# A change to a kernel

A Trainium2 kernel in raw Bass. Each change is traced through the code before it is run; then its result is given, and at the end why.

## The inputs

From the reference program:

~~~python
D_MODEL = 1024
BATCH = 1
SEQ = 1024
DEPTH = 2
DEC_BATCH = 8
DEC_SEQ = 4
PAST_LEN = 2048
PAGE_SIZE = 128
N_META = 16
D_CONV = D_MODEL // 2
CONV_W = 3
HEAD_DIM = 64
N_HEADS = (D_MODEL // 2) // HEAD_DIM
N_KV = 2
GROUP = N_HEADS // N_KV
WINDOW = 128
BLOCK = 128
Q_DIM = N_HEADS * HEAD_DIM
KV_DIM = N_KV * HEAD_DIM
POOL_WINDOWS = (2, 4, 8, 16)
N_POOL_GROUPS = len(POOL_WINDOWS)
POOL_GROUP_DIM = D_MODEL // N_POOL_GROUPS
POOL_MAX = 16
D_FF = 4 * D_MODEL
EPS = 1e-6
NEG = -1e30
N_EVEN = (DEPTH + 1) // 2
N_ODD = DEPTH // 2
D_IN_EVEN = 3 * D_CONV + Q_DIM + 2 * KV_DIM
D_MIX_EVEN = D_CONV + Q_DIM
SPLITS = (D_CONV, 2 * D_CONV, 3 * D_CONV, 3 * D_CONV + Q_DIM, 3 * D_CONV + Q_DIM + KV_DIM)
kernel_name = 'hybrid_conv_swa_pool_decoder'
_drawn_inputs = setup_inputs
def setup_inputs(seed: int = 0) -> dict:
    key = jax.random.key(seed)
    ks = jax.random.split(key, 20)
    f32 = jnp.float32
    def nrm(k, shape, scale):
        return jax.random.normal(k, shape, f32) * scale
    win_rows = min(WINDOW, PAST_LEN)
    return {
        'x_prompt': nrm(ks[0], (BATCH, SEQ, D_MODEL), 1.0),
        'x_sample': nrm(ks[1], (DEC_BATCH, DEC_SEQ, D_MODEL), 1.0),
        'state_conv': nrm(ks[2], (N_EVEN, DEC_BATCH, CONV_W - 1, D_CONV), 1.0),
        'cache_k_win': nrm(ks[3], (N_EVEN, DEC_BATCH, win_rows, N_KV, HEAD_DIM), 1.0),
        'cache_v_win': nrm(ks[4], (N_EVEN, DEC_BATCH, win_rows, N_KV, HEAD_DIM), 1.0),
        'state_pool': nrm(ks[5], (N_ODD, DEC_BATCH, POOL_MAX - 1, D_MODEL), 1.0),
        'meta_tokens': nrm(ks[6], (N_META, D_MODEL), 1.0),
        'norm_mix': 1.0 + nrm(ks[7], (DEPTH, D_MODEL), 0.02),
        'norm_mlp': 1.0 + nrm(ks[8], (DEPTH, D_MODEL), 0.02),
        'w_in_even': nrm(ks[9], (N_EVEN, D_MODEL, D_IN_EVEN), D_MODEL ** -0.5),
        'conv_w': nrm(ks[10], (N_EVEN, CONV_W, D_CONV), CONV_W ** -0.5),
        'q_norm': 1.0 + nrm(ks[11], (N_EVEN, HEAD_DIM), 0.02),
        'k_norm': 1.0 + nrm(ks[12], (N_EVEN, HEAD_DIM), 0.02),
        'attn_sinks': nrm(ks[13], (N_EVEN, N_HEADS), 0.5),
        'w_out_even': nrm(ks[14], (N_EVEN, D_MIX_EVEN, D_MODEL), D_MIX_EVEN ** -0.5),
        'w_pool': nrm(ks[15], (N_ODD, N_POOL_GROUPS, POOL_GROUP_DIM, POOL_GROUP_DIM), POOL_GROUP_DIM ** -0.5),
        'pool_scale': 1.0 + nrm(ks[16], (N_ODD, D_MODEL), 0.1),
        'w_up': nrm(ks[17], (DEPTH, D_MODEL, D_FF), D_MODEL ** -0.5),
        'w_down': nrm(ks[18], (DEPTH, D_FF, D_MODEL), D_FF ** -0.5),
    }
def setup_inputs(seed=0):
    import zlib
    import numpy as np
    out = dict(_drawn_inputs(seed))
    spreads = {}
    factors = {'norm_mlp': 2.687, 'q_norm': 8.0, 'k_norm': 3.144, 'attn_sinks': 64.0, 'pool_scale': 5.679}
    for name, (base, spread) in spreads.items():
        noise = np.random.default_rng([zlib.crc32(name.encode()), seed]).standard_normal(out[name].shape)
        drawn = base * np.exp(spread * noise) if base else spread * noise
        out[name] = __import__('jax').numpy.asarray(drawn.astype(out[name].dtype))
    for name, factor in factors.items():
        out[name] = (out[name] * factor).astype(out[name].dtype)
    return out
~~~

## The kernel

This version passes the check below. Parts that the changes do not touch are left out, as marked.

~~~python
from contextlib import ExitStack
import numpy as np
import concourse.bass as bass
from concourse import mybir
F32 = mybir.dt.float32
F32R = mybir.dt.float32r
ALU = mybir.AluOpType
ACT = mybir.ActivationFunctionType
AX_X = mybir.AxisListType.X
P = 128
D = 1024
KC = D // P
SEQ, N_META, NB_S, T_S = 1024, 16, 8, 4
NS = NB_S * T_S
NPR = N_META + SEQ
NT = NPR + NS
DH, N_HEADS, N_KV = 64, 8, 2
W = 128
# ... lines 19 to 27 left out
W_OUT, W_MLP0 = 18, 26
M_OUT, M_MLP0, M_POOL = 54, 110, 110
# ... lines 30 to 32 left out
N_HALF, N_SAMPLE_HALF = 18, 2
# ... lines 34 to 38 left out
UNITS, UPS = 32, 16
TOK0 = (0, N_META)
NP = ((NT - 0) // 4, (NT - N_META) // 4)
HALF_COLS = 2 * NP[0]
(A11, A12, S2, S1, S3, S4, A22) = range(7)
(B11, B21, T2, T1, T3, B22, T4) = range(7)
STORED = (B11, B22, T1, T3, T2, B21, T4)
R_SLOTS = 7
N_POOL_BLOCKS = 4
TILE_STARTS = ((16, 120, 224, 328, 432, 536), (536, 643, 750, 857, 964, NT))
TILES = [(h[i], h[i + 1]) for h in TILE_STARTS for i in range(5)]
BAND_W = 108
# ... lines 51 to 56 stand in the diff
def order(U):
# ... lines 58 to 70 stand in the diff
def operand_set(U):
    v = U % UNITS
    return 5 * (U // UNITS) + (0 if v < UPS else 1 + (v - UPS) // 4)
# ... lines 74 to 77 left out
def last_output(w):
    if w < W_OUT:
        return 9 * (w // 3) + 6 + w % 3
    half, s = divmod(w - W_OUT, 4)
    return M_OUT + 24 * half + (16, 24)[half] + 2 * s + 1
# ... lines 83 to 113 left out
R_NMIX, R_NMLP, R_CONV, R_Q, R_K, R_ALL = 0, 16, 32, 44, 45, 46
def trunk_kernel(nc, ins, outs):
# ... lines 116 to 119 left out
    with ctx:
        def sem(name):
            return ctx.enter_context(nc.semaphore(name))
# ... lines 123 to 183 left out
        b_hi, b_lo, b_full, b_spare = {}, {}, {}, {}
# ... lines 185 to 189 left out
        ring, misc_at = place("ring", [P, R_SLOTS, 2, 512], F32R, ring_at)
# ... lines 191 to 223 left out
        acc_x = [ctx.enter_context(nc.psum_tensor(f"out{i}", [P, 2, 512], F32)) for i in range(2)]
        acc_z = ctx.enter_context(nc.psum_tensor("scores", [P, 2, 512], F32))
        acc_y = ctx.enter_context(nc.psum_tensor("turned", [P, 2, 512], F32))
        out_bank = [acc_x[i // 2][:, i % 2, :] for i in range(4)]
        acc_w = [acc_z, acc_y]
# ... lines 229 to 242 left out
        out_ready, out_freed = sem("out_ready"), sem("out_freed")
# ... lines 244 to 262 left out
        states_seen, states_added = sem("states_seen"), sem("states_added")
        pool_act_hi, pool_act = sem("pool_act_hi"), sem("pool_act")
        scale_in, pool_scaled, tail_scaled = sem("scale_in"), sem("pool_scaled"), sem("tail_scaled")
        z_ready, win_added = sem("z_ready"), sem("win_added")
        pool_tail_ready, pool_tail_stored = sem("pool_tail_ready"), sem("pool_tail_stored")
        wide_in, sums_made = [sem(f"wide_in{u}") for u in range(2)], sem("sums_made")
        left_hi, left_ready = sem("left_hi"), sem("left_ready")
        products = sem("products")
        acc_read = [sem(f"acc_read{q}") for q in range(7)]
        h11_made, h11_stored = [[sem(f"h11_{w}{u}") for u in range(2)] for w in ("made", "stored")]
        h22_made, h22_stored = [[sem(f"h22_{w}{u}") for u in range(2)] for w in ("made", "stored")]
        ts_made, ts_stored = [[sem(f"ts_{w}{u}") for u in range(2)] for w in ("made", "stored")]
        h21_made, h21_stored = [[sem(f"h21_{w}{u}") for u in range(2)] for w in ("made", "stored")]
        t4_made, t4_stored = [[sem(f"t4_{w}{u}") for u in range(2)] for w in ("made", "stored")]
        right_in = [sem(f"right_in{r}") for r in range(7)]
        right_hi = [sem(f"right_hi{r}") for r in range(7)]
        right_lo = [sem(f"right_lo{r}") for r in range(7)]
        x_kept, x_back = sem("x_kept"), sem("x_back")
# ... lines 281 to 286 stand in the diff
        h_dram = nc.dram_tensor("h_dram", (7, P, UPS, HALF_COLS), F32, kind="Internal").ap()
        x_keep = nc.dram_tensor("x_keep", (P, 4, NT), F32, kind="Internal").ap()
        def gain(n, c):
            row = (R_NMIX, R_NMLP, R_NMIX + KC, R_NMLP + KC)[n] + c
            return prm[:, row:row + 1]
        def half(h):
            n, kv = divmod(h, 2)
            q0 = 0 if n == 0 else N_META + W * (n - 1)
# ... lines 295 to 302 left out
        def sum_view(q, U):
            w = wide[U % 2]
            view = w if is_up(U) else w[:, :, :].rearrange("p (a b) n -> p b a n", b=2)
            def block(i, k):
                chunks = view[:, 4 * k:4 * k + 4] if is_up(U) else view[:, k]
                return chunks[:, :, P * i:P * (i + 1)]
            return {A11: block(0, 0), A12: block(0, 1), "A21": block(1, 0), A22: block(1, 1)}[q]
        def cells(t, n, part):
            return t[:, ring_slot(n), part, :].rearrange("p (k n) -> p k n", k=4)
        def left_source(U, q):
            if q == S1:
                return cells(ring_full, block_no(U, S1), 1)
            return sum_view({S2: A11, S3: "A21", S4: A12}[q] if q in (S2, S3, S4) else q, U)
        def pool_block(g):
            return wide[0][:, 2 * g:2 * g + 2, :]
# ... lines 318 to 324 stand in the diff
            return xT[:, 2 * j + i, t0:t0 + 2 * NP[L]].rearrange("p (a n) -> p a n", a=2)
        def acc_view(q, U):
            bank = acc_w[U % 2] if q in (1, 3, 5) else acc_x[U % 2]
            return bank[:, :, 0:NP[U // UNITS]]
        def hid_view(d, U):
            return hid[:, U % 2, d, 0:2 * NP[U // UNITS]].rearrange("p (a n) -> p a n", a=2)
        def keep_view(t, U):
            return t[U % 2][:, :, 0:NP[U // UNITS]]
# ... lines 333 to 339 stand in the diff
                    return b_full[B22]
                return b_full[T2] if p == 2 else b_spare[T3]
            return {B11: b_full[T1], B21: b_full[T4], B22: b_spare[T4]}[r]
# ... lines 343 to 372 left out
        def piece_cols(n, p):
            c0, c1 = NORM_PIECES[n][p]
            t0 = NORM_PIECES[n][0 if p < 2 else 2][0]
            return c0, c1, c0 - t0, c1 - t0
        block = ctx.enter_context(nc.Block())
        @block.sync
        def _(sp):
# ... lines 380 to 401 left out
            def load_wide(U):
                L, v = divmod(U, UNITS)
                if v < UPS:
                    src = w_up[L][:, 256 * v:256 * (v + 1)]
                else:
                    g, j = divmod(v - UPS, 4)
                    src = w_down[L][D * g:D * (g + 1), 256 * j:256 * (j + 1)]
                sp.dma_start(wide[U % 2][:, :, :], src.rearrange("(k p) n -> p k n", p=P)).then_inc(wide_in[U % 2], 16)
# ... lines 410 to 412 left out
            def store_hidden(U, b0, b1, d, ready, stored):
                sp.wait_ge(ready[U % 2], pairs_before(U) + 1)
                n = 2 * NP[U // UNITS]
                sp.dma_start(h_dram[d:d + b1 - b0, :, U % UNITS, 0:n].rearrange("d p n -> p d n"), hid[:, U % 2, b0:b1, 0:n])\
                    .then_inc(stored[U % 2], 16)
# ... lines 418 to 429 left out
            def next_wide(U):
                sp.wait_ge(left_ready, block_no(U, last_left(U)) + 1)
                if U + 2 < 2 * UNITS:
                    load_wide(U + 2)
# ... lines 434 to 439 stand in the diff
                    load_right(a, B11)
                store_hidden(a, 0, 1, STORED.index(B11), h11_made, h11_stored)
# ... lines 442 to 464 left out
            def down_pair(a):
# ... lines 466 to 483 left out
                if a % UNITS == UPS:
                    wait_stored(UPS // 2 * (a // UNITS + 1))
                    sp.dma_start(xT[:, 4:8, TOK0[a // UNITS]:NT], x_keep[:, :, TOK0[a // UNITS]:NT]).then_inc(x_back, 16)
                if last:
# ... lines 488 to 494 stand in the diff
            sp.wait_ge(w_lo_done, W_MLP0)
            load_wide(0)
            sp.wait_ge(out_freed, M_OUT + 24)
# ... lines 498 to 518 left out
            sp.wait_ge(x_kept, 16 * 8)
            sp.wait_ge(pool_tail_stored, 16)
            for a in range(UNITS, 2 * UNITS - 4, 2):
# ... lines 522 to 534 stand in the diff
            sp.wait_ge(stored_sp, 16 * 10)
        @block.gpsimd
        def _(pool):
# ... lines 538 to 615 left out
        def _(pe):
            def product(out, lhs, rhs, first, last, resumed=False):
                skip = resumed
                nc.tensor.matmul(out, lhs[0], rhs[0], start=first, stop=False, skip_group_check=skip)
                nc.tensor.matmul(out, lhs[0], rhs[1], start=False, stop=False, skip_group_check=skip)
                return nc.tensor.matmul(out, lhs[1], rhs[0], start=False, stop=last, skip_group_check=skip)
# ... lines 622 to 655 left out
            def stats(n, p):
                k = stat_no(n, p)
                c0, c1 = NORM_PIECES[n][p]
                out, mean = acc_y[:, k % 2, 0:c1 - c0], const[:, C_MEAN:C_MEAN + P]
                pe.wait_ge(sum_begun, begun_no(n, p) + 1)
                pe.wait_ge(added, added_at(add_no(n, p) + (4 if p == 3 else 6)))
                if k >= 2:
                    pe.wait_ge(log_made, k - 1)
                ins_ = nc.tensor.matmul(out, mean, rs[:, c0:c1], start=True, stop=p < 3)
                if p == 3:
                    for i in (5, 6):
                        pe.wait_ge(squared, add_no(n, p) + i + 1)
                        ins_ = nc.tensor.matmul(out, mean, square_view(n, add_no(n, p) + i, c1 - c0), start=False, stop=i == 6)
                ins_.then_inc(mean_made, 1)
# ... lines 670 to 835 left out
            def one_product(U, q, midway=None):
                L, n = U // UNITS, block_no(U, q)
# ... lines 838 to 847 left out
                elif q == 1:
                    if U >= 2:
                        pe.wait_ge(acc_read[5], U - 1)
                    if U == UNITS:
                        pe.wait_ge(states_added, 1)
# ... lines 853 to 859 stand in the diff
                    if q == T2 and U % UNITS < 2 and piece:
                        pe.wait_ge(right_lo[T2], hi_count(T2, U))
                    if piece and midway:
                        midway()
                    cols = slice(NP[L] * piece, NP[L] * (piece + 1))
                    for k in range(4):
                        lhs = [ring[:, slot, part, P * k:P * (k + 1)] for part in range(2)]
                        rhs = [b_hi[q][:, k, cols], b_lo[q][:, k, cols]]
# ... lines 868 to 874 stand in the diff
                    if a == UNITS and t == 1:
                        stats(3, 3)
# ... lines 877 to 977 left out
        def _(act):
# ... lines 979 to 1123 left out
            def scale_chunk(n, p, c):
                c0, c1, x0, x1 = piece_cols(n, p)
                dst = b_spare[T4 if c >= 4 else T1]
                nc.scalar.activation(dst[:, c % 4, x0:x1], xT[:, c, c0:c1], ACT.Copy, scale=gain(n, c)).then_inc(x_scaled, 1)
            def pair_square(a, t):
# ... lines 1129 to 1135 stand in the diff
                    nc.scalar.activation(rs[:, HALF_COLS * l:HALF_COLS * (l + 1)], src, ACT.Square).then_inc(sum_begun, 1)
                    return
                if k >= add_no(2, 0) + 2:
                    act.wait_ge(added, added_at(k - 2))
                nc.scalar.activation(square_view(2, k, HALF_COLS), src, ACT.Square).then_inc(squared, 1)
            def rsqrt(n, p):
                k = stat_no(n, p)
                c0, c1 = NORM_PIECES[n][p]
                act.wait_ge(mean_made, k + 1)
                nc.scalar.activation(rs[:, c0:c1], acc_y[:, k % 2, 0:c1 - c0], ACT.Ln,
                                     bias=prm[:, R_ALL:R_ALL + 1]).then_inc(log_made, 1)
                act.wait_ge(log_made, k + 1)
                nc.scalar.activation(rs[:, c0:c1], rs[:, c0:c1], ACT.Exp, scale=-0.5).then_inc(rs_made, 1)
            def left_hi_part(U, q):
                n = block_no(U, q)
                if q in (A11, A12, A22):
                    act.wait_ge(wide_in[U % 2], 16 * wide_no(U))
                else:
                    act.wait_ge(sums_made, sum_no(U, q) + 1)
                if n >= R_SLOTS:
                    act.wait_ge(products, n - R_SLOTS + 1)
                else:
                    act.wait_ge(out_ready, last_output(W_OUT + 4 + (ring_slot(n) + 2) % 4) + 1)
                nc.scalar.activation(cells(ring, n, 0), left_source(U, q), ACT.Copy).then_inc(left_hi, 1)
# ... lines 1160 to 1170 left out
            def first_right_hi(r, U, p=None):
                L = U // UNITS
                n = 2 * NP[L]
                if r in (B11, B21):
                    act.wait_ge(xn_made, 8 * L + 2 * p + (1, 2)[r])
# ... lines 1176 to 1209 stand in the diff
                nc.scalar.activation(keep_view(keep_2, U), acc_view(2, U), ACT.Copy).then_inc(acc_read[2], 1)
            def keep_fourth(U):
                act.wait_ge(products, block_no(U, 3) + 1)
                act.wait_ge(acc_read[1], U + 1)
                nc.scalar.activation(keep_view(keep_1, U), acc_view(3, U), ACT.Copy).then_inc(acc_read[3], 1)
            def hidden21(U):
# ... lines 1216 to 1218 left out
                if pairs_before(U):
                    act.wait_ge(t4_stored[U % 2], 16 * pairs_before(U))
                dst = hid_view(3, U)
                nc.scalar.activation(dst, acc_view(6, U), ACT.Relu).then_inc(acc_read[6], 1)
# ... lines 1223 to 1229 stand in the diff
                act.wait_ge(act_step, act_steps[0])
                nc.scalar.activation(dst, dst, ACT.Square).then_inc(made[U % 2], 1)
            def up_reads(a, t):
# ... lines 1233 to 1260 left out
            def next_lefts(a, t):
# ... lines 1262 to 1269 left out
                if t == 8:
                    left_hi_part(a + 3, A11)
                if t == 9:
# ... lines 1273 to 1278 stand in the diff
                if L:
                    rsqrt(n, 3)
                    first_right_hi(T2, a, 2)
# ... lines 1282 to 1335 left out
            def pool_act_hi_part(h, c):
                c0 = HALF_AT[h]
                U = UNITS - 4 + c // 2
# ... lines 1339 to 1345 stand in the diff
                for c in range(KC):
                    act.wait_ge(out_freed, M_OUT + 24 + 8 * p + c + 1)
                    square_chunk(1, p, c)
# ... lines 1349 to 1359 left out
                    if p == 3:
                        if c < 2:
# ... lines 1362 to 1378 stand in the diff
                k = stat_no(2, h)
                act.wait_ge(mean_made, k + 1)
# ... lines 1381 to 1462 left out
        def _(dve):
            steps = [0]
            def then(ins_):
                ins_.then_inc(dve_step, 1)
                steps[0] += 1
                dve.wait_ge(dve_step, steps[0])
            def f32(t):
                return t.bitcast(F32)
# ... lines 1471 to 1613 left out
            def conv(s):
# ... lines 1615 to 1630 left out
                elif part == 1:
# ... lines 1632 to 1636 left out
                    for tap in range(3):
                        row = R_CONV + 4 * tap + j
                        wt = prm[:, row:row + 1]
                        for sl, samples in parts:
# ... lines 1641 to 1644 left out
                            else:
                                ins_ = nc.vector.scalar_tensor_tensor(out=y, in0=src, scalar=wt, in1=y, op0=ALU.mult,
# ... lines 1647 to 1697 left out
            def normed(n, p, high):
                c0, c1, x0, x1 = piece_cols(n, p)
                dve.wait_ge(rs_made, stat_no(n, p) + 1)
                dst = (b_full if p < 2 else b_spare)[T4 if high else T1]
                if p >= 2:
                    dve.wait_ge(x_scaled, 16 * (n // 2) + 8 * (p - 2) + 4 * high + 4)
                    part = dst[:, :, x0:x1]
                    nc.vector.tensor_tensor(part, part, rs[:, c0:c1].unsqueeze(1).to_broadcast([P, 4, c1 - c0]), ALU.mult)\
                        .then_inc(xn_made, 1)
                    return
                for k in range(4):
                    c = 4 * high + k
                    ins_ = nc.vector.scalar_tensor_tensor(out=dst[:, k, x0:x1], in0=xT[:, c, c0:c1], scalar=gain(n, c),
                                                          in1=rs[:, c0:c1], op0=ALU.mult, op1=ALU.mult)
                ins_.then_inc(xn_made, 1)
# ... lines 1713 to 1730 left out
            def sums(U):
                sum_of(U, S1)
                sum_of(U, S3)
                sum_of(U, S2)
            def left_lo_part(U, q):
                n = block_no(U, q)
                dve.wait_ge(left_hi, n + 1)
                nc.vector.tensor_tensor(cells(ring, n, 1), left_source(U, q), f32(cells(ring, n, 0)), ALU.subtract)\
                    .then_inc(left_ready, 1)
# ... lines 1740 to 1750 left out
            def right_lo_part(r, U, src=None):
                n = 2 * NP[U // UNITS]
                src = b_full[r] if src is None else src
                dve.wait_ge(right_hi[r], hi_count(r, U))
                nc.vector.tensor_tensor(b_lo[r][:, :, 0:n], src[:, :, 0:n], f32(b_hi[r][:, :, 0:n]), ALU.subtract)\
                    .then_inc(right_lo[r], 1)
# ... lines 1757 to 1768 left out
            def first_rights(U, p, t):
                L = U // UNITS
                x0, x1 = piece_cols((1, 3)[L], p)[2:]
                t1, t4 = (b_full[r][:, :, x0:x1] for r in (T1, T4))
                b12, b22 = (b_spare[r][:, :, x0:x1] for r in (T1, T4))
                t2, t3 = raw_right(T2, U, p)[:, :, x0:x1], b_full[T3][:, :, x0:x1]
# ... lines 1775 to 1778 left out
                elif t == T2:
                    dve.wait_ge(xn_made, 8 * L + 2 * p + 2)
                    dve.wait_ge(out_ready, (M_MLP0 if p == 3 else M_OUT + 24, map_output(9, 1) + 1)[L])
                    nc.vector.tensor_tensor(t2, b22, t1, ALU.subtract).then_inc(first_t2, 1)
                elif t == T3:
# ... lines 1784 to 1796 stand in the diff
                    dve.wait_ge(ts_stored[u], 16 * pairs_before(U))
                h = hid_view(0, U)
                nc.vector.tensor_tensor(h, acc_view(1, U), keep_view(keep_1, U), ALU.add).then_inc(acc_read[1], 1)
# ... lines 1800 to 1804 left out
            def hidden22(U):
# ... lines 1806 to 1808 left out
                if pairs_before(U):
                    dve.wait_ge(t4_made[u], pairs_before(U))
                h = hid_view(2, U)
# ... lines 1812 to 1824 stand in the diff
                then(nc.vector.scalar_tensor_tensor(out=h12, in0=h12, scalar=0.0, in1=h12, op0=ALU.max, op1=ALU.mult))
                dve.wait_ge(h11_stored[u], 16 * (pairs_before(U) + 1))
                dve.wait_ge(h22_made[u], pairs_before(U) + 1)
# ... lines 1828 to 1831 left out
            def last_right(U):
# ... lines 1833 to 1835 left out
                dve.wait_ge(ts_made[u], pairs_before(U) + 1)
                t2, t4 = hid_view(2, U), hid_view(3, U)
                nc.vector.tensor_tensor(t4, t4, t2, ALU.subtract).then_inc(t4_made[u], 1)
# ... lines 1839 to 1845 stand in the diff
            def up_reads(a, t):
                q, u = divmod(t, 2)
                if q == 1:
# ... lines 1849 to 1876 left out
            def next_lefts(a, t):
# ... lines 1878 to 1890 left out
                if t == 10:
                    left_lo_part(a + 2, A12)
                if t == 11:
# ... lines 1894 to 1899 stand in the diff
                if L:
                    left_lo_part(b, A12)
# ... lines 1902 to 1944 left out
                if L:
                    first_rights(a, 2, T4)
                    first_rights(a, 3, T4)
# ... lines 1948 to 1954 stand in the diff
                left_lo_part(a, A22)
                left_lo_part(b, A22)
# ... lines 1957 to 1992 left out
            for p in range(4):
                for oc in range(KC):
# ... lines 1995 to 2002 left out
                    if p == 3:
                        if oc == 0:
# ... lines 2005 to 2017 stand in the diff
                a, b = TILES[i]
                for half_ in range(2):
# ... lines 2020 to 2104 left out
~~~

## The check

Each version is built for the chip and then run in the instruction-level simulator with its race detector on. The run must end, and the outputs must be finite and agree with the reference within bounds. A version can fail by a data race, a semaphore race, a deadlock, NaN or inf, wrong values, a read of memory that it has not written, or a refusal by the build. The simulator fills memory that was never written with NaN and refuses most reads of bytes that still belong to an earlier tile.

## Change 1, to the kernel above

~~~diff
--- before.py
+++ after.py
@@ -51,6 +51,8 @@
 HALF_AT, HALF_IN = (1, 521), (535, 551)
 NORM_PIECES = {1: PIECES_OUT, 3: ((16, 328), (328, 544), (544, 857), (857, NT))}
 PIECE_TILES = (3, 6, 8, 10)
+PLAIN = (0,)
+PLAIN_LEFTS = 9
 ORDER, LAST_ORDER = (0, 1, 2, 3, 4, 5, 6), (0, 1, 2, 3, 4, 6, 5)
 def is_up(U):
     return U % UNITS < UPS
@@ -58,13 +60,21 @@
     return LAST_ORDER if U // 2 == UNITS // 2 - 1 else ORDER
 def last_left(U):
     return order(U)[6]
+def is_plain(U):
+    return U % UNITS < 2 and U // UNITS in PLAIN
+def plain_before(U):
+    return sum(1 for L in PLAIN if U // 2 > UNITS // 2 * L)
+def pair_start(U):
+    return 14 * (U // 2) - (14 - PLAIN_LEFTS) * plain_before(U) + (N_POOL_BLOCKS if U >= UNITS else 0)
 def block_no(U, q):
-    return 14 * (U // 2) + 2 * order(U).index(q) + U % 2 + (N_POOL_BLOCKS if U >= UNITS else 0)
+    return pair_start(U) + 2 * order(U).index(q) + U % 2
+def plain_no(U, q):
+    return pair_start(U) + (8 if q == "A11 again" else 4 * (U % 2) + (A11, A12, "A21", A22).index(q))
 def ring_slot(n):
     return (n + 2) % R_SLOTS
 def first_use(U):
     v = U % UNITS
-    return v < 2 or v >= UPS and v % 4 < 2
+    return v < (4 if U // UNITS in PLAIN else 2) or v >= UPS and v % 4 < 2
 def last_use(U):
     v = U % UNITS
     return UPS - 2 <= v < UPS or v >= UPS and v % 4 >= 2 and v < UNITS - 2
@@ -281,6 +291,9 @@
         sum_begun, squared, added = sem("sum_begun"), sem("squared"), sem("added")
         mean_made, log_made, rs_made = sem("mean_made"), sem("log_made"), sem("rs_made")
         x_scaled, xn_made = sem("x_scaled"), sem("xn_made")
+        opened, combined = sem("opened"), sem("combined")
+        b12_hi, b12_lo = sem("b12_hi"), sem("b12_lo")
+        h12_made = [sem(f"h12_made{u}") for u in range(2)]
         first_t2, first_t3, first_t4 = sem("first_t2"), sem("first_t3"), sem("first_t4")
         dve_step = sem("dve_step")
         act_step = sem("act_step")
@@ -318,7 +331,7 @@
         def wide_no(U):
             return U // 2 + 1 + (1 if U >= UNITS and U % 2 == 0 else 0)
         def sum_no(U, q):
-            return 8 * (U // 2) + (6 + U % 2 if q == S4 else 3 * (U % 2) + {S1: 0, S3: 1, S2: 2}[q])
+            return 8 * (U // 2 - plain_before(U)) + (6 + U % 2 if q == S4 else 3 * (U % 2) + {S1: 0, S3: 1, S2: 2}[q])
         def quadrant(U, i, l):
             L, j = U // UNITS, (U % UNITS) % 4
             t0 = TOK0[L] + 2 * NP[L] * l
@@ -333,7 +346,14 @@
         def pairs_before(U):
             return (UPS * (U // UNITS) + min(U % UNITS, UPS)) // 2
         def hi_count(r, U):
-            return operand_set(U) + 1 + ((1 + U // UNITS) if r in (B11, B21, T2) else 0)
+            halved = [(B11, B21, B22) if L in PLAIN else (B11, B21, T2) for L in range(U // UNITS + 1)]
+            return operand_set(U) + 1 + sum(r in rs_ for rs_ in halved)
+        def read_no(q, U):
+            return U + 1 - (2 * plain_before(U) if q in (0, 2, 4) else 0)
+        def plain_count(L):
+            return PLAIN.index(L)
+        def combos_before(L):
+            return 2 * sum(l not in PLAIN for l in range(L))
         def raw_right(r, U, p=None):
             if r == T2:
                 if U // UNITS:
@@ -434,6 +454,20 @@
             def store_t4(U):
                 for u in range(2):
                     store_hidden(U + u, 3, 4, STORED.index(T4), t4_made, t4_stored)
+            def plain_pair(a):
+                b = a + 1
+                if a:
+                    sp.wait_ge(x_kept, 128)
+                for U in (a, b):
+                    store_hidden(U, 0, 1, STORED.index(B11), h11_made, h11_stored)
+                    store_hidden(U, 3, 4, STORED.index(B21), h21_made, h21_stored)
+                for U, q in ((b, A22), (a, "A11 again")):
+                    sp.wait_ge(left_ready, plain_no(U, q) + 1)
+                    load_wide(U + 2)
+                store_hidden(a, 2, 3, STORED.index(B22), h22_made, h22_stored)
+                store_hidden(b, 2, 3, STORED.index(B22), h22_made, h22_stored)
+                store_hidden(a, 0, 3, STORED.index(T1), ts_made, ts_stored)
+                store_hidden(b, 0, 3, STORED.index(T1), ts_made, ts_stored)
             def up_pair(a):
                 b, last = a + 1, last_use(a)
                 if last:
@@ -488,7 +522,9 @@
                     for r in (T1, T3, B22, T4):
                         load_right(a, r)
             def pair(a):
-                if is_up(a):
+                if is_plain(a):
+                    plain_pair(a)
+                elif is_up(a):
                     up_pair(a)
                 else:
                     down_pair(a)
@@ -522,13 +558,13 @@
                 pair(a)
             pair(2 * UNITS - 4)
             for q in (1, 4, 5, 6):
-                sp.wait_ge(acc_read[q], 2 * UNITS - 2)
+                sp.wait_ge(acc_read[q], read_no(q, 2 * UNITS - 3))
             for j in range(2):
                 sp.dma_start(outs["y_cols"][:, 2 * j:2 * j + 2, :], xT[:, 2 * j:2 * j + 2, N_META:NT]).then_inc(stored_sp, 16)
             pair(2 * UNITS - 2)
             for q, i, l in ((1, 0, 0), (4, 1, 1), (5, 0, 1), (6, 1, 0)):
                 for j in range(2, 4):
-                    sp.wait_ge(acc_read[q], 2 * UNITS - 3 + j)
+                    sp.wait_ge(acc_read[q], read_no(q, 2 * UNITS - 4 + j))
                     t0 = 2 * NP[1] * l
                     sp.dma_start(outs["y_cols"][:, 2 * j + i, t0:t0 + 2 * NP[1]],
                                  xT[:, 2 * j + i, N_META + t0:N_META + t0 + 2 * NP[1]]).then_inc(stored_sp, 16)
@@ -853,7 +889,7 @@
                     if U % UNITS == 1:
                         pe.wait_ge(log_made, (4, 10)[L])
                 else:
-                    pe.wait_ge(acc_read[q - 2], U + 1)
+                    pe.wait_ge(acc_read[q - 2], read_no(q - 2, U))
                 out = acc_view(q, U)
                 slot = ring_slot(n)
                 for piece in range(2):
@@ -868,7 +904,57 @@
                         begin = k == 0 and q in (0, 1, 3)
                         ins_ = product(out[:, piece, :], lhs, rhs, begin, k == 3, q not in (0, 1, 3))
                 ins_.then_inc(products, 1)
+            def plain_product(U, q, r, out, begin, midway=None):
+                L, slot = U // UNITS, ring_slot(plain_no(U, q))
+                pe.wait_ge(left_ready, plain_no(U, q) + 1)
+                if q == A11 and r == B11 and L:
+                    pe.wait_ge(win_added, 18 + 2 * (U % 2))
+                for piece in range(2):
+                    if q == A11 and r == B11 and L == 0:
+                        pe.wait_ge(out_freed, M_MLP0 - 2 * (U % 2) - 1 + piece)
+                    if r == "B12":
+                        pe.wait_ge(b12_lo, 2 * plain_count(L) + 1 + piece)
+                    else:
+                        pe.wait_ge(right_lo[r], hi_count(r, U) - 1 + piece)
+                    if piece and midway:
+                        midway()
+                    cols = slice(NP[L] * piece, NP[L] * (piece + 1))
+                    at_ = T3 if r == "B12" else r
+                    for k in range(4):
+                        lhs = [ring[:, slot, part, P * k:P * (k + 1)] for part in range(2)]
+                        rhs = [b_hi[at_][:, k, cols], b_lo[at_][:, k, cols]]
+                        ins_ = product(out[:, piece, 0:NP[L]], lhs, rhs, begin and k == 0, k == 3, not begin)
+                return ins_
+            def plain_pair(a):
+                b, L = a + 1, a // UNITS
+                for U in (a, b):
+                    x, w = acc_x[U % 2], acc_w[U % 2]
+                    ins_ = plain_product(U, A11, B11, x, True, (lambda: stats(*((3, 2) if a else (1, 3)))) if U == a else None)
+                    if U == a:
+                        ins_.then_inc(products, 1)
+                    plain_product(U, A12, B21, x, False).then_inc(opened, 1)
+                    if U == UNITS:
+                        pe.wait_ge(states_added, 1)
+                    if U == b:
+                        pe.wait_ge(log_made, (4, 10)[L])
+                    plain_product(U, "A21", B11, w, True)
+                    plain_product(U, A22, B21, w, False).then_inc(opened, 1)
+                pe.wait_ge(acc_read[1], read_no(1, a))
+                plain_product(a, A12, B22, acc_x[0], True).then_inc(products, 1)
+                pe.wait_ge(acc_read[3], read_no(3, a))
+                plain_product(a, "A21", "B12", acc_w[0], True).then_inc(products, 1)
+                plain_product(a, A22, B22, acc_w[0], False).then_inc(products, 1)
+                plain_product(a, "A11 again", "B12", acc_x[0], False).then_inc(opened, 1)
+                pe.wait_ge(acc_read[1], read_no(1, b))
+                plain_product(b, A11, "B12", acc_x[1], True).then_inc(products, 1)
+                pe.wait_ge(acc_read[3], read_no(3, b))
+                plain_product(b, "A21", "B12", acc_w[1], True)
+                plain_product(b, A12, B22, acc_x[1], False).then_inc(products, 2)
+                plain_product(b, A22, B22, acc_w[1], False).then_inc(products, 2)
             def pair(a):
+                if is_plain(a):
+                    plain_pair(a)
+                    return
                 for t in range(14):
                     one_product(a + t % 2, order(a)[t // 2],
                                 (lambda: stats(*((3, 2) if a else (1, 3)))) if a % UNITS == t == 0 else None)
@@ -1129,7 +1215,7 @@
                 q = [q for q in order(a) if q in (1, 4, 5, 6)][t // 2]
                 i, l = {1: (0, 0), 4: (1, 1), 5: (0, 1), 6: (1, 0)}[q]
                 U = a + t % 2
-                act.wait_ge(acc_read[q], U + 1)
+                act.wait_ge(acc_read[q], read_no(q, U))
                 src = xT[:, 2 * (U % 4) + i, HALF_COLS * l:HALF_COLS * (l + 1)]
                 k = pair_square_no(a, t)[1]
                 if k is None:
@@ -1176,34 +1262,34 @@
                     x0, x1 = piece_cols((1, 3)[L], p)[2:]
                     src, cols = raw_right(r, U), slice(x0, x1)
                 elif r == T2:
-                    act.wait_ge(first_t2, 2 * L + p - 1)
+                    act.wait_ge(first_t2, combos_before(L) + p - 1)
                     x0, x1 = piece_cols((1, 3)[L], p)[2:]
                     src, cols = raw_right(T2, U, p), slice(x0, x1)
                 elif r == T1:
-                    act.wait_ge(first_t2, 2 * L + 2)
-                    act.wait_ge(first_t3, 2 * L + 2)
+                    act.wait_ge(first_t2, combos_before(L) + 2)
+                    act.wait_ge(first_t3, combos_before(L) + 2)
                     src, cols = b_full[T1], slice(0, n)
                 elif r == T3:
                     act.wait_ge(right_lo[T2], hi_count(T2, U))
-                    act.wait_ge(*((first_t3, 4) if L else (first_t4, 2)))
+                    act.wait_ge(*((first_t3, combos_before(L) + 2) if L else (first_t4, 2)))
                     src, cols = b_full[T3], slice(0, n)
                 elif r == B22:
                     act.wait_ge(xn_made, 8 * L + 8)
                     src, cols = raw_right(B22, U), slice(0, n)
                 else:
-                    act.wait_ge(right_lo[B22], operand_set(U) + 1)
+                    act.wait_ge(right_lo[B22], hi_count(B22, U))
                     src, cols = b_full[T4], slice(0, n)
                 nc.scalar.activation(b_hi[r][:, :, cols], src[:, :, cols], ACT.Copy).then_inc(right_hi[r], 1)
             def keep_first(U):
                 act.wait_ge(products, block_no(U, 0) + 1)
                 if U % UNITS < 2:
                     act.wait_ge(mean_made, (4, 10)[U // UNITS])
-                if U >= 2:
-                    act.wait_ge(acc_read[4], U - 1)
+                if U >= 2 and not is_plain(U - 2):
+                    act.wait_ge(acc_read[4], read_no(4, U - 2))
                 nc.scalar.activation(keep_view(keep_1, U), acc_view(0, U), ACT.Copy).then_inc(acc_read[0], 1)
             def keep_sum(U):
                 act.wait_ge(products, block_no(U, 2) + 1)
-                if U % UNITS < 2:
+                if U % UNITS < 2 or is_plain(U - 2):
                     act.wait_ge(xn_made, 8 * (U // UNITS + 1))
                 if U >= 2:
                     act.wait_ge(acc_read[5], U - 1)
@@ -1223,7 +1309,7 @@
                 act.wait_ge(acc_read[6], U + 1)
                 nc.scalar.activation(dst, dst, ACT.Square).then_inc(h21_made[U % 2], 1)
             def hidden_square(U, d, read, made):
-                act.wait_ge(acc_read[read], U + 1)
+                act.wait_ge(acc_read[read], read_no(read, U))
                 dst = hid_view(d, U)
                 nc.scalar.activation(dst, dst, ACT.Relu).then_inc(act_step, 1)
                 act_steps[0] += 1
@@ -1273,6 +1359,79 @@
                     left_hi_part(a + 2, A12)
                 if t == 10:
                     left_hi_part(a + 3, A12)
+            def plain_left_hi(U, q):
+                n = plain_no(U, q)
+                if q != "A11 again":
+                    act.wait_ge(wide_in[U % 2], 16 * wide_no(U))
+                if n >= R_SLOTS:
+                    act.wait_ge(products, n - R_SLOTS + 1)
+                else:
+                    act.wait_ge(out_ready, last_output(W_OUT + 4 + (ring_slot(n) + 2) % 4) + 1)
+                nc.scalar.activation(cells(ring, n, 0), sum_view(A11 if q == "A11 again" else q, U), ACT.Copy).then_inc(left_hi, 1)
+            def plain_right_hi(r, L, p):
+                x0, x1 = piece_cols((1, 3)[L], p)[2:]
+                if L == 0:
+                    act.wait_ge(out_ready, M_MLP0)
+                act.wait_ge(xn_made, 8 * L + 2 * p + (2 if r == B22 else 1))
+                src, done = (b_spare[T4], right_hi[B22]) if r == B22 else (b_spare[T1], b12_hi)
+                nc.scalar.activation(b_hi[B22 if r == B22 else T3][:, :, x0:x1], src[:, :, x0:x1], ACT.Copy).then_inc(done, 1)
+            def plain_combined_hi(r, a):
+                L = a // UNITS
+                n = 2 * NP[L]
+                done = 4 * plain_count(L)
+                if r == T2:
+                    act.wait_ge(combined, done + 2)
+                elif r == T4:
+                    act.wait_ge(combined, done + 4)
+                elif r == T3:
+                    act.wait_ge(combined, done + 4)
+                    act.wait_ge(products, plain_no(a, A11) + 7)
+                else:
+                    act.wait_ge(right_lo[T3], hi_count(T3, a))
+                src = b_spare[T1] if r == T3 else b_full[r]
+                nc.scalar.activation(b_hi[r][:, :, 0:n], src[:, :, 0:n], ACT.Copy).then_inc(right_hi[r], 1)
+            def plain_hidden(U, d, ready, q, made):
+                act.wait_ge(*ready)
+                act.wait_ge(x_kept, 64 * (U // UNITS + 1))
+                act.wait_ge(xn_made, 8 * (U // UNITS) + 4)
+                if pairs_before(U):
+                    act.wait_ge(ts_stored[U % 2], 16 * pairs_before(U))
+                    act.wait_ge(t4_stored[U % 2], 16 * pairs_before(U))
+                dst = hid_view(d, U)
+                bank = (acc_w if q in (3, 5) else acc_x)[U % 2][:, :, 0:NP[U // UNITS]]
+                nc.scalar.activation(dst, bank, ACT.Relu).then_inc(acc_read[q], 1)
+                act.wait_ge(acc_read[q], read_no(q, U))
+                nc.scalar.activation(dst, dst, ACT.Square).then_inc(made[U % 2], 1)
+            def plain_pair(a):
+                b, L = a + 1, a // UNITS
+                n0, seen = plain_no(a, A11), 5 * plain_count(L)
+                plain_left_hi(a, A22)
+                plain_left_hi(b, A11)
+                rsqrt(1, 3)
+                plain_right_hi(B22, L, 2)
+                plain_right_hi("B12", L, 2)
+                plain_left_hi(b, A12)
+                plain_left_hi(b, "A21")
+                plain_hidden(a, 0, (opened, seen + 1), 1, h11_made)
+                plain_left_hi(b, A22)
+                plain_right_hi(B22, L, 3)
+                plain_right_hi("B12", L, 3)
+                plain_hidden(a, 3, (opened, seen + 2), 3, h21_made)
+                plain_hidden(b, 0, (opened, seen + 3), 1, h11_made)
+                plain_combined_hi(T2, a)
+                plain_hidden(b, 3, (opened, seen + 4), 3, h21_made)
+                plain_combined_hi(T4, a)
+                plain_left_hi(a, "A11 again")
+                left_hi_part(a + 2, A11)
+                plain_hidden(a, 2, (products, n0 + 4), 5, h22_made)
+                left_hi_part(a + 3, A11)
+                plain_hidden(a, 1, (opened, seen + 5), 6, h12_made)
+                left_hi_part(a + 2, A12)
+                plain_hidden(b, 1, (products, n0 + 7), 6, h12_made)
+                plain_combined_hi(T3, a)
+                left_hi_part(a + 3, A12)
+                plain_hidden(b, 2, (products, n0 + 9), 5, h22_made)
+                plain_combined_hi(T1, a)
             def first_pair(a):
                 b, L = a + 1, a // UNITS
                 n = (1, 3)[L]
@@ -1339,7 +1498,8 @@
                 act.wait_ge(products, (block_no(UNITS - 1, B21), block_no(UNITS - 1, last_left(UNITS - 1)))[h] + 1)
                 act.wait_ge(acc_read[6 if c % 2 else 1], U + 1)
                 if h:
-                    act.wait_ge(acc_read[4 if c % 2 else 5], U + 1)
+                    q = 4 if c % 2 else 5
+                    act.wait_ge(acc_read[q], read_no(q, U))
                 nc.scalar.activation(p_hi[h][:, c, :], xT[:, c, c0:c0 + HALF_IN[h]], ACT.Copy, scale=gain(2, c))\
                     .then_inc(pool_act_hi, 1)
             for p in range(4):
@@ -1362,17 +1522,13 @@
                             scale_chunk(1, 2, c + 6)
                         if c == 0:
                             first_right_hi(B21, 0, 1)
-                        if c == 2:
-                            left_hi_part(0, A11)
-                        if c == 4:
-                            left_hi_part(1, A11)
-                        if c == 6:
-                            left_hi_part(0, A12)
+                        if c in (2, 4, 6):
+                            plain_left_hi(0, (A11, A12, "A21")[c // 2 - 1])
                         if c >= 2:
                             scale_chunk(1, 3, c - 2)
             scale_chunk(1, 3, 6)
             scale_chunk(1, 3, 7)
-            first_pair(0)
+            plain_pair(0)
             for a in range(2, UNITS, 2):
                 pair(a)
             def row_rsqrt(h):
@@ -1784,13 +1940,13 @@
                     dve.wait_ge(out_ready, (M_MLP0, M_POOL + 40)[L])
                     nc.vector.tensor_tensor(t3, b22, b12, ALU.subtract).then_inc(first_t3, 1)
                 else:
-                    dve.wait_ge(first_t2, 2 * L + p - 1)
+                    dve.wait_ge(first_t2, combos_before(L) + p - 1)
                     dve.wait_ge(right_lo[B21], hi_count(B21, U))
                     nc.vector.tensor_tensor(t4, t4, t2, ALU.subtract).then_inc(first_t4, 1)
             def hidden11(U):
                 u = U % 2
                 dve.wait_ge(products, block_no(U, 1) + 1)
-                dve.wait_ge(acc_read[0], U + 1)
+                dve.wait_ge(acc_read[0], read_no(0, U))
                 if U % UNITS < 2:
                     dve.wait_ge(x_kept, 64 * (U // UNITS + 1))
                 if pairs_before(U):
@@ -1812,13 +1968,13 @@
                 nc.vector.tensor_tensor(h, acc_view(4, U), keep_view(keep_1, U), ALU.add).then_inc(acc_read[4], 1)
                 if U % UNITS < 2:
                     return
-                dve.wait_ge(acc_read[4], U + 1)
+                dve.wait_ge(acc_read[4], read_no(4, U))
                 nc.vector.scalar_tensor_tensor(out=h, in0=h, scalar=0.0, in1=h, op0=ALU.max, op1=ALU.mult)\
                     .then_inc(h22_made[u], 1)
             def hidden12(U):
                 u = U % 2
                 dve.wait_ge(products, block_no(U, 5) + 1)
-                dve.wait_ge(acc_read[2], U + 1)
+                dve.wait_ge(acc_read[2], read_no(2, U))
                 h11, h12, h22 = (hid_view(d, U) for d in range(3))
                 nc.vector.tensor_tensor(h12, acc_view(5, U), keep_view(keep_2, U), ALU.add).then_inc(acc_read[5], 1)
                 dve.wait_ge(acc_read[5], U + 1)
@@ -1839,7 +1995,8 @@
             def add_product(U, q):
                 dve.wait_ge(products, block_no(U, q) + 1)
                 if q in (1, 4, 5):
-                    dve.wait_ge(acc_read[{1: 0, 4: 3, 5: 2}[q]], U + 1)
+                    q0 = {1: 0, 4: 3, 5: 2}[q]
+                    dve.wait_ge(acc_read[q0], read_no(q0, U))
                 i, l = ((0, 0), (0, 0), (0, 1), (1, 1), (1, 1), (0, 1), (1, 0))[q]
                 x = quadrant(U, i, l)
                 nc.vector.tensor_tensor(x, acc_view(q, U), x, ALU.add).then_inc(acc_read[q], 1)
@@ -1894,6 +2051,91 @@
                     left_lo_part(a + 3, A12)
                 if t == 13:
                     sums(a + 2)
+            def plain_left_lo(U, q):
+                n = plain_no(U, q)
+                dve.wait_ge(left_hi, n + 1)
+                nc.vector.tensor_tensor(cells(ring, n, 1), sum_view(A11 if q == "A11 again" else q, U), f32(cells(ring, n, 0)),
+                                        ALU.subtract).then_inc(left_ready, 1)
+            def plain_right_lo(r, a, p):
+                L = a // UNITS
+                x0, x1 = piece_cols((1, 3)[L], p)[2:]
+                if r == B22:
+                    dve.wait_ge(right_hi[B22], hi_count(B22, a) - (3 - p))
+                    src, done = b_spare[T4], right_lo[B22]
+                else:
+                    dve.wait_ge(b12_hi, 2 * plain_count(L) + p - 1)
+                    src, done = b_spare[T1], b12_lo
+                at_ = B22 if r == B22 else T3
+                nc.vector.tensor_tensor(b_lo[at_][:, :, x0:x1], src[:, :, x0:x1], f32(b_hi[at_][:, :, x0:x1]), ALU.subtract)\
+                    .then_inc(done, 1)
+            def plain_combined(r, a):
+                L = a // UNITS
+                n, done = 2 * NP[L], 4 * plain_count(L)
+                t1, t2, t4 = (b_full[r_][:, :, 0:n] for r_ in (T1, T2, T4))
+                b12, b22 = (b_spare[r_][:, :, 0:n] for r_ in (T1, T4))
+                if r == T1:
+                    dve.wait_ge(xn_made, 8 * L + 8)
+                    dve.wait_ge(right_lo[B11], hi_count(B11, a))
+                    nc.vector.tensor_tensor(t1, b12, t1, ALU.subtract).then_inc(combined, 1)
+                elif r == T2:
+                    dve.wait_ge(combined, done + 1)
+                    nc.vector.tensor_tensor(t2, b22, t1, ALU.subtract).then_inc(combined, 1)
+                elif r == T4:
+                    dve.wait_ge(combined, done + 2)
+                    dve.wait_ge(right_lo[B21], hi_count(B21, a))
+                    nc.vector.tensor_tensor(t4, t4, t2, ALU.subtract).then_inc(combined, 1)
+                else:
+                    dve.wait_ge(b12_lo, 2 * plain_count(L) + 2)
+                    dve.wait_ge(right_lo[B22], hi_count(B22, a))
+                    nc.vector.tensor_tensor(b12, b22, b12, ALU.subtract).then_inc(combined, 1)
+            def plain_combined_lo(r, a):
+                L = a // UNITS
+                if r == T2:
+                    dve.wait_ge(combined, 4 * plain_count(L) + 3)
+                right_lo_part(r, a, b_spare[T1] if r == T3 else None)
+            def plain_products_of(U):
+                u = U % 2
+                h11, h12, h22 = (hid_view(d, U) for d in range(3))
+                made = pairs_before(U) + 1
+                dve.wait_ge(h12_made[u], plain_count(U // UNITS) + 1)
+                dve.wait_ge(h11_stored[u], 16 * made)
+                then(nc.vector.tensor_tensor(h11, h12, h11, ALU.subtract))
+                dve.wait_ge(h22_made[u], made)
+                nc.vector.tensor_tensor(h12, h22, h12, ALU.subtract)
+                dve.wait_ge(h22_stored[u], 16 * made)
+                nc.vector.tensor_tensor(h22, h22, h11, ALU.subtract).then_inc(ts_made[u], 1)
+            def plain_pair(a):
+                b, L = a + 1, a // UNITS
+                n = (1, 3)[L]
+                plain_left_lo(a, A22)
+                normed(n, 2, 0)
+                normed(n, 2, 1)
+                plain_left_lo(b, A11)
+                plain_right_lo(B22, a, 2)
+                plain_right_lo("B12", a, 2)
+                normed(n, 3, 0)
+                normed(n, 3, 1)
+                plain_left_lo(b, A12)
+                plain_left_lo(b, "A21")
+                plain_left_lo(b, A22)
+                plain_right_lo(B22, a, 3)
+                plain_right_lo("B12", a, 3)
+                plain_combined(T1, a)
+                plain_combined(T2, a)
+                plain_combined(T4, a)
+                plain_combined(T3, a)
+                plain_combined_lo(T2, a)
+                plain_left_lo(a, "A11 again")
+                plain_combined_lo(T4, a)
+                left_lo_part(a + 2, A11)
+                left_lo_part(a + 3, A11)
+                left_lo_part(a + 2, A12)
+                plain_products_of(a)
+                plain_combined_lo(T3, a)
+                left_lo_part(a + 3, A12)
+                plain_combined_lo(T1, a)
+                sums(a + 2)
+                plain_products_of(b)
             def first_pair(a):
                 b, L = a + 1, a // UNITS
                 n = (1, 3)[L]
@@ -1948,7 +2190,7 @@
                 right_lo_part(T3, a)
                 left_lo_part(a, S3)
                 left_lo_part(b, S3)
-                dve.wait_ge(first_t4, 2 * L + 2)
+                dve.wait_ge(first_t4, combos_before(L) + 2)
                 right_lo_part(B22, a, b_spare[T4])
                 left_lo_part(a, S4)
                 left_lo_part(b, S4)
@@ -2005,13 +2247,9 @@
                             first_right_lo(B11, 0, 1)
                         if oc == 1:
                             first_right_lo(B21, 0, 1)
-                        if oc == 3:
-                            left_lo_part(0, A11)
-                        if oc == 4:
-                            left_lo_part(1, A11)
-                        if oc == 5:
-                            normed(1, 2, 0)
-            first_pair(0)
+                        if oc in (3, 5, 7):
+                            plain_left_lo(0, (A11, A12, "A21")[oc // 2 - 1])
+            plain_pair(0)
             for a in range(2, UNITS, 2):
                 pair(a)
             def add_windows(i):
~~~

### Trace

1. Hunks in order.
- `PLAIN`, `PLAIN_LEFTS`, `pair_start`, `plain_no`, `block_no`: ring numbering. Units 0 and 1 now use 9 left blocks.
- `first_use`: units 2 and 3 of layer 0 also count.
- New semaphores: `opened`, `combined`, `b12_hi`, `b12_lo`, two `h12_made`.
- `sum_no`, `hi_count`, `read_no`, `combos_before`: counts.
- Sync: `plain_pair` stores `hid` and loads `wide` for 2 and 3. The final waits use `read_no`.
- Tensor: `plain_product`, `plain_pair` over `acc_x` and `acc_w`.
- Scalar: `plain_*` functions, `keep_*` waits, three early left blocks.
- Vector: `plain_*` functions, early left lows, `normed(1, 2, 0)` moved.

2. Ring numbering. Unit 0 has A11, A12, A21, A22 as 0 to 3, unit 1 has 4 to 7, "A11 again" is 8. `pair_start(2)` = 14 - 5 = 9. Scalar writes 0,1,2 in the p == 3 loop, then 3,4,5,6,7,8, then `left_hi_part` 9 (U2 A11), 10 (U3 A11), 11, 12. Vector's lows follow the same order. The counters `left_hi` and `left_ready` match block numbers.

3. Does `products` free a slot too soon? The increments:
- 1 after A11*B11 of a. That frees block 0, whose B12 product uses block 8.
- 2 after A12*B22, 3 after A21*B12, 4 after A22*B22. These are the last uses of blocks 1 to 3.
- "A11 again" increments only `opened`.
- 5 after b's A11*B12. Then +2 gives 7, after b's A21*B12 and A12*B22, and +2 gives 9.
Blocks 4 to 8 are finished at those values. Block 7 waits for 1, block 8 for 2, block 9 for 3, block 12 for 6 and is met by 7. The Trainium skill's TensorE page states that matmuls complete in program order, so the grouped increments hold.

4. First ring fill. Block 0 is in slot 2 and waits `out_ready` 104. Block 1 waits 106, block 2 waits 108. Scalar reaches them at c = 2, 4, 6, after `out_freed` 105, 107, 109. Vector wants them at oc = 3, 5, 7. At oc = 7 the scalar side needs only outputs through oc = 6, so no cycle appears.

5. PSUM starts. U0 waits `out_freed` 109 and 110, U1 waits 107 and 108. With four output banks, outputs 108 and 109 sit in banks 0 and 1 (`acc_x[0]`), outputs 106 and 107 in banks 2 and 3. For `acc_y`, used by `stats`, unit b waits `log_made` 4 before A21*B11. Each piece is its own bank, and `start` is set only at k == 0 of the opening product, so the second product accumulates. C11 and C21 are read before reuse: `acc_read[1]` and `acc_read[3]` at 1 for a and 2 for b.

6. Which matrix reaches which hidden block? `block(i, k)` has i as output half. `acc_x` gets A11*B11+A12*B21 = h11, `acc_w` gets h21. The second round has `acc_w[0]` = A21*B12+A22*B22 = h22, read at `products` 4. `acc_x[0]` = A12*B22+A11*B12 = h12, read at `opened` 5. For b, h12 is read at 7 and h22 at 9. `opened` counts 1,2 for a, 3,4 for b, 5 last. The values agree.

7. Count of `acc_read`. Plain units increment 1, 3, 5, 6 once each and 0, 2, 4 never. `read_no` subtracts 2 for those three from U = 2 onward. `hidden11(2)` wants `acc_read[0]` 1, which `keep_first(2)` gives. `keep_first(32)` wants `acc_read[4]` 31 - 2 = 29, the total through unit 30. The final waits give 60 for q 4 and 62 for the others after unit 61. The waits of q == 1 on `acc_read[5]` at U - 1 still name the last reader of `acc_w`.

8. Right counts. B22 is now written in two pieces in layer 0: `hi_count(B22, 0)` = 2. At U = 32, `operand_set` is 5 and layer 0 made 2 + 4 = 6, so the single write makes 7, and `hi_count` gives 5 + 1 + 1 = 7. T2: layer 0 makes 1 + 4 = 5, layer 1 adds two, 7 = 5 + 1 + 1. B11: 2 + 4 + 2 = 8 = 6 + 2. All match.

9. Is B12, parked in `b_hi[T3]` and `b_lo[T3]`, overwritten while in use? `plain_combined_hi(T3, a)` waits `products` 7. All four B12 products are issued before the increment to 7. The low part follows `right_hi[T3]`. Closed by `act.wait_ge(products, plain_no(a, A11) + 7)`.

10. The raw sources. The old waits of the T1 and T4 branches (readers of `b_spare[T1]` and `b_spare[T4]` finished) suggest that the spares lie over the split operands of the same name. `b_spare[T4]` is last read by T3's combination, and T4's high part waits `combined` 4. `b_spare[T1]` then holds T3 until `right_lo[T3]`, for which T1's high part waits. In-place T1 = B12 - B11 waits `right_lo[B11]`. T4 = B21 - T2 waits `right_lo[B21]`. T3 over B12 follows `b12_lo` 2, which implies `b12_hi` 2. T2 now fills all of `b_full[T2]`, where before its second piece went to `b_spare[T3]`. The placement lines are left out. This write comes after `out_ready` 110 and `xn_made` 8, so output-phase data and norm data there would be dead.

11. Does `hid` clobber live x? Its 2 * 4 * 536 words equal four chunks of 1072, which fits an overlay of `xT[:, 4:8]`. `plain_hidden` waits `x_kept` 64 and `xn_made` 4, covering the store and the last vector reads.

12. Hidden combinations. T1 = h12 - h11 waits `h11_stored`, and `then` waits for its completion. T3 = h22 - h12 overwrites h12, which has no store. T2 = h22 - T1 waits `h22_stored`. The middle write of h12 has no increment of its own: is it covered by `ts_made`? The skill calls VectorE strict FIFO, and its DRAIN holds the next op until the pipe is empty, so the later increment covers it. The store of d 0..3 goes to indices 2,3,4 = T1,T3,T2, in the right order. B21 goes from d 3 to index 5. The T4 store and `last_right` for units 0 and 1 must come in the next pair; those lines are left out.

13. Deadlock walk. Scalar's `rsqrt(1, 3)` needs `stats` in the middle of the first product, which needs block 0, `out_freed` 110 and `right_lo[B11]` 2, all issued earlier. Scalar B22 piece 2 needs `xn_made` 6, vector's second normed. Vector then needs only scalar work already ahead. "A11 again" needs `products` 2, which needs `acc_read[1]` 1 and `right_lo[B22]` 2, both earlier. Block 9 needs `load_wide(2)`, which sync issues after four stores whose makers precede it and `left_ready` 9. Vector's low of block 8 follows T2's low, whose high is already issued. `sums(a + 2)` may need `products` 9. That depends on `acc_read[1]` and `acc_read[3]` at 2, already given. No cycle.

14. Removed waits. `keep_sum(2)` now waits `xn_made` 8 through `is_plain(U - 2)`. `keep_first(2)` has `mean_made` 4 from the earlier `rsqrt` on the same queue. `first_t2`, `first_t3` and `first_t4` start at zero in layer 1, and `combos_before(1)` = 0. `sum_no(2, S1)` = 0, the first sum made.

15. Weighing. No printed line leads to a fault. The riskiest new accesses are the reuse of `b_hi[T3]`, closed by the wait for `products` 7, and the full write of `b_full[T2]`, whose placement is not printed. Remaining doubt lies in left-out lines that may count blocks or sets in the old way. The forecast is a pass.

Verdict before the run: it passes the check (chance of passing: 77 in 100).

### Result

The version passed the check. It also gave the right result on a Trainium2 chip.

## Why change 1 passed

A near version failed with a data race:

~~~text
RaceCondition: Single-core race (core 0)
READ(b_full6_112) without proper synchronization with prior op WRITE(b_full6_112) which is DVE instruction #1253, but this READ is only synchronized with DVE instructions through #1252.
Prior Instruction I-22301 : DVE TensorTensor wait:S[right_lo1]>=8 out=[dt.float32@b_full6_112_set:[[2144, 128], [536, 4], [1, 313]]] in=[dt.float32@b_full6_112_set:[[2144, 128], [536, 4], [1, 313]], dt.float32@b_full5_108_set:[[2144, 128], [536, 4], [1, 313]]] op=AluOpType.subtract  update:S[first_t4]++1
[cut]
~~~

From that version to this one:

~~~diff
--- before.py
+++ after.py
@@ -1278,5 +1278,5 @@
                     src, cols = raw_right(B22, U), slice(0, n)
                 else:
-                    act.wait_ge(right_lo[B22], operand_set(U) + 1)
+                    act.wait_ge(right_lo[B22], hi_count(B22, U))
                     src, cols = b_full[T4], slice(0, n)
                 nc.scalar.activation(b_hi[r][:, :, cols], src[:, :, cols], ACT.Copy).then_inc(right_hi[r], 1)
~~~

The easiest place to break was the scalar copy of `b_full[T4]` in layer 1's first pair. The code decides it: a threshold that is to prove a new increment must exceed every increment made earlier.

On the vector engine, `dve.wait_ge(first_t4, combos_before(L) + 2)` precedes `right_lo_part(B22, a, b_spare[T4])`. So B22's layer 1 increment implies that both in-place T4 subtractions finished. The scalar copy has no `first_t4` wait of its own and relies on `right_lo[B22]`.

Before the change, layer 0 raised `right_lo[B22]` 5 times, and `operand_set(32) + 1` = 6 named layer 1's increment. The plain pair makes B22 in two pieces, so layer 0 now gives 2 + 4 = 6. The near version's 6 is therefore met before layer 1 writes T4. `hi_count(B22, 32)` = 5 + 1 + 1 = 7 restores the order.

The message fits. Its write subtracts in place, waits `right_lo1` >= 8, which is `hi_count(B21, 32)`, updates `first_t4` and covers 313 columns, the piece 544 to 857. The reader is cut off; likely it is the copy with `src, cols = b_full[T4], slice(0, n)`, since that wait is the only line that differs. The version with 7 passed in the simulator and gave the right result on a chip. The near version on a chip: not run.

The trace in hindsight. The forecast was right. Step 8 came nearest: it recounted B22 as 7 in layer 1 but never quoted the T4 branch that waits on it, nor its tie to `first_t4`. Step 12 gives a wrong reason for a conclusion that held, "so the later increment covers it": the Trainium skill's VectorE page calls DRAIN a start-to-start gap, "not a data-visibility fence", so DRAIN cannot carry it, but the passing run, with the race detector on, found no fault in the store that waits on `ts_made` alone. Step 10 rested on left-out placement lines ("suggest that the spares lie over"), and step 12 left the T4 store and `last_right` unseen; the pass found no fault in either. Counts recomputed in steps 3 to 8 agree with the code.

To carry over. When one layer starts raising a shared cumulative semaphore in two pieces instead of one, recompute every later threshold on it, including waits that use it only as a stand-in for another write's completion.
